# A change to a kernel

A Trainium2 kernel in raw Bass. Each change is traced through the code before it is run; then its result is given, and at the end why.

## The inputs

From the reference program:

~~~python
D_MODEL = 1024
BATCH = 1
SEQ = 2048
DEPTH = 1
N_MIXERS = 2
N_SSM_LAYERS = (DEPTH + N_MIXERS - 1) // N_MIXERS
N_ATTN_LAYERS = DEPTH // N_MIXERS
SSM_EXPAND = 2
SSM_D_INNER = SSM_EXPAND * D_MODEL
SSM_HEAD_DIM = 64
SSM_HEADS = SSM_D_INNER // SSM_HEAD_DIM
SSM_STATE = 128
SSM_GROUPS = 8
SSM_HEADS_PER_GROUP = SSM_HEADS // SSM_GROUPS
SSM_CONV = 4
SSM_CHUNK = 256
SSM_CONV_DIM = SSM_D_INNER + 2 * SSM_GROUPS * SSM_STATE
SSM_IN_DIM = SSM_D_INNER + SSM_CONV_DIM + SSM_HEADS
ATTN_HEADS = 16
ATTN_HEAD_DIM = D_MODEL // ATTN_HEADS
MOBA_BLOCK = 256
MOBA_TOPK = 3
Q_BLOCK = 128
N_EXPERTS = 32
N_EXPERT_GROUPS = 4
EXPERTS_PER_GROUP = N_EXPERTS // N_EXPERT_GROUPS
TOP_K = 2
D_EXPERT = 512
DEEPNORM_ALPHA = (2.0 * DEPTH) ** 0.25
DEEPNORM_BETA = (8.0 * DEPTH) ** -0.25
LN_EPS = 1e-5
RMS_EPS = 1e-5
NEG_INF = -1e30
kernel_name = "hybrid_ssd_moba_grouped_moe_deepnorm"
~~~

The reference program's inputs, by name, type and shape:

~~~text
x: float32 [1, 2048, 1024]
c: float32 [1, 1024]
w_ada: float32 [1, 1024, 6144]
b_ada: float32 [1, 6144]
ln_g: float32 [1, 2, 1024]
ln_b: float32 [1, 2, 1024]
ssm_w_in: float32 [1, 1024, 6176]
ssm_conv_w: float32 [1, 4, 4096]
ssm_conv_b: float32 [1, 4096]
ssm_dt_bias: float32 [1, 32]
ssm_a_log: float32 [1, 32]
ssm_d: float32 [1, 32]
ssm_norm_w: float32 [1, 2048]
ssm_w_out: float32 [1, 2048, 1024]
attn_w_qkv: float32 [0, 1024, 3072]
attn_w_o: float32 [0, 1024, 1024]
w_router: float32 [1024, 32]
b_router: float32 [32]
moe_w_gate: float32 [1, 32, 1024, 512]
moe_w_up: float32 [1, 32, 1024, 512]
moe_w_down: float32 [1, 32, 512, 1024]
~~~

## The kernel

This version passes the check below. Parts that the changes do not touch are left out, as marked.

~~~python
from contextlib import ExitStack
import concourse.bass as bass
from concourse import mybir
F32 = mybir.dt.float32
F32R = mybir.dt.float32r
I32 = mybir.dt.int32
ALU = mybir.AluOpType
ACT = mybir.ActivationFunctionType
AX = mybir.AxisListType
P = 128
D = 1024
SEQ = 2048
KK = D // P
TT = SEQ // P
# ... lines 15 to 23 left out
SUBS = SPAN // P
# ... lines 25 to 29 left out
TAPS = 4
# ... lines 31 to 37 left out
EPS = 1e-5
# ... lines 39 to 42 left out
def in_loop(i, low=0, high=1 << 30):
    return not isinstance(i, int) or low <= i < high
def constants(nc, k, ctx):
    block = ctx.enter_context(nc.Block())
    @block.gpsimd
    def _(pool):
# ... lines 49 to 53 left out
        nc.gpsimd.memset(k.negh[:], -0.5).then_inc(k.const_set, 1)
        nc.gpsimd.iota(k.tidx_i[:], pattern=[[1, P]], base=0, channel_multiplier=0).then_inc(k.const_set, 1)
        nc.gpsimd.iota(k.tok_i[:], pattern=[[P, TT]], base=0, channel_multiplier=1).then_inc(k.const_set, 1)
        nc.gpsimd.memset(k.eps[:], EPS).then_inc(k.const_set, 1)
# ... lines 58 to 80 left out
def mixer_steps(nc, k):
    with ExitStack() as ctx:
        sb, ps, sem = k.makers(ctx)
# ... lines 84 to 97 left out
        with ExitStack() as early:
            first, _, _ = k.makers(early)
            wring = [first(f"w_ada_ring{n}", [P, D]) for n in range(KK)]
        hm.append(sb("hm1", [P, 2, KK, SPAN], F32R))
        zero = sb("zero_rows", [P, GW])
        with ExitStack() as early:
# ... lines 104 to 106 left out
            with ExitStack() as earlier:
                c_tanh = k.makers(earlier)[0]("c_tanh", [P, D])
# ... lines 109 to 127 left out
        with ExitStack() as early:
            first, _, _ = k.makers(early)
            nv, e, u = (first(n, [P, GROUPS, SUBS * RH]) for n in "nv e u".split())
            row_end = first("row_end", [P, 2, GROUPS, SUBS * RH])
            dtb, al = first("dtb", [P, HEADS]), first("al", [P, HEADS])
        wada, csr = sb("w_ada_part", [P, D]), sb("cs_row", [P, D])
# ... lines 134 to 139 left out
        small_in, bias_in, bias_one, slice_done, slice_added, wdt_hi_s, wdt_lo_s = (sem(n) for n in (
            "small_in bias_in bias_one slice_done slice_added wdt_hi_s wdt_lo_s").split())
        slice_in = [sem(f"slice_in{n}") for n in range(KK)]
        x_in = [sem(f"x_in{n}") for n in range(XR)]
        full, hm_hi, hm_lo, piece_dt, al_done, dts_done, dt_tr, par_done, v_done, chain, act_chain, ac_mm, end_mm = (
            sem(n) for n in ("full hm_hi hm_lo piece_dt al_done dts_done dt_tr par_done v_done chain act_chain ac_mm "
                             "end_mm").split())
        row_ready, row_out = sem("row_ready"), sem("row_out")
        piece_out = [sem(f"piece_out{n}") for n in range(HR)]
        saved = [sem(f"saved{n}") for n in range(2)]
# ... lines 150 to 156 left out
        def heads_of(row):
            return row[:].rearrange("p (g r) -> p g r", g=GROUPS).unsqueeze(2).to_broadcast([P, GROUPS, SUBS, RH])
        def pieces_at(j):
            return () if j < 4 else (2 * j - 8, 2 * j - 7) if j < 8 else (j,)
        w_in = [sem(f"w_in{r}") for r in range(RAW)]
        hm_in = [sem(f"hm_in{b}") for b in range(2)]
        y_stored = [sem(f"y_stored{h}") for h in range(2)]
        c_in, c_th, csr_done, ada_in, ada_done = (sem(n) for n in "c_in c_th csr_done ada_in ada_done".split())
        (w_hi_s, w_lo_s, ac_in, zero_set, zero_out, proj, pj_read, halo, tap, th_done, silu, zmm, zth_done, zs_done,
         xs_tr, b_tr, g_mm, ymm, stmm, yn_tr, xs_out, bs_out, yt_out, diff, seg, ex, gm_done, wt, stm_done, st_done,
         t1_done, y_done, yn_done, sq_done, xdt_done, xend_done, xd_done, y3, gt, ms_done, rs_done) = (
             sem(n) for n in (
                 "w_hi_s w_lo_s ac_in zero_set zero_out proj pj_read halo tap th_done silu zmm zth_done zs_done "
                 "xs_tr b_tr g_mm ymm stmm yn_tr xs_out bs_out yt_out diff seg ex gm_done wt stm_done st_done "
                 "t1_done y_done yn_done sq_done xdt_done xend_done xd_done y3 gt ms_done rs_done").split())
# ... lines 172 to 177 left out
        def cols(j, a=0, n=SUBS):
# ... lines 179 to 182 left out
        def _(sp):
# ... lines 184 to 197 left out
            def rows(i):
# ... lines 199 to 205 left out
                sp.dma_start(dec[:].rearrange("p n t -> p (n t)"),
                             k.acd.rearrange("(i n) t -> i (n t)", i=STEPS)[(i % SPANS) * GROUPS + i // SPANS]
                             .partition_broadcast(P)).then_inc(ac_in, 16)
# ... lines 209 to 213 left out
            def ada_load(n):
# ... lines 215 to 220 left out
                sp.dma_start(wada[:], k.d["w_ada_t"][2 * D + n * P:2 * D + (n + 1) * P, :]).then_inc(ada_in, 16)
            def clear(g):
                n = MAXT // 2 // GROUPS
                sp.dma_start(k.ysd[(MAXT // 2 + n * g) * P:(MAXT // 2 + n * g + n) * P, :]
                             .rearrange("(p t) (q n) -> p (t q) n", p=P, n=GW),
                             zero[:].unsqueeze(1).to_broadcast([P, n * D // GW, GW])).then_inc(zero_out, 16)
# ... lines 227 to 242 left out
            sp.dma_start(csr[:], k.d["c_row"][0].partition_broadcast(P)).then_inc(c_in, 16)
# ... lines 244 to 299 left out
        def _(pool):
            def products(j, h):
                part = cols(j, 2 * h, 2)
# ... lines 303 to 327 left out
            def root(j, h):
                part = slice(2 * h, 2 * h + 2)
                pool.wait_ge(sq_done, 4 * j + 2 * h + 2)
                nc.gpsimd.tensor_tensor(ms[:, part], ss[:, part], k.eps[:], ALU.add).then_inc(ms_done, 1)
                pool.wait_ge(ms_done, 2 * j + h + 1)
                nc.gpsimd.tensor_tensor(rs[:, part], ms[:, part], k.negh[:], ALU.pow).then_inc(rs_done, 1)
# ... lines 334 to 531 left out
        def _(act):
# ... lines 533 to 545 left out
            def out_proj(i, m):
# ... lines 547 to 553 left out
                nc.scalar.activation(cv[m % 2][:], pj[m % 2][:], ACT.Identity, bias=par[:, TAPS:TAPS + 1],
                                     scale=par[:, TAPS - 1:TAPS]).then_inc(pj_read, 1)
# ... lines 556 to 581 left out
            def squares(j, h):
                act.wait_ge(gt, 2 * j + h + 1)
                if j:
                    act.wait_ge(ms_done, 2 * j + h - 1)
                for a in range(2 * h, 2 * h + 2):
                    nc.scalar.activation(t1[h][:, a % 2], xw[:, a], ACT.Square, scale=0.5 * GW ** -0.5,
                                         accum_out=ss[:, a:a + 1]).then_inc(sq_done, 1)
            def gates(i, h):
# ... lines 590 to 592 left out
                nc.scalar.activation(zs[i % 2][:, 2 * h:2 * h + 2].rearrange("p a n -> p (a n)"), pz[:], ACT.Tanh,
                                     scale=0.5).then_inc(zth_done, 1)
            def hm_high(b, first, last):
                for p in range(KK * b + first, KK * b + last):
                    kk = p % KK
                    if b != 1:
                        act.wait_ge(x_in[p % XR], 16 * (p // XR + 1))
                        act.wait_ge(slice_added, KK if b else kk + 1)
                        nc.scalar.activation(xq[p % XR][:], xq[p % XR][:], ACT.Identity, bias=mcol[:, kk:kk + 1],
                                             scale=mcol[:, KK + kk:KK + kk + 1]).then_inc(full, 1)
# ... lines 603 to 629 left out
            act.dma_start(dtb[:], k.d["dt_bias"].partition_broadcast(P)).then_inc(small_in, 16)
            act.dma_start(al[:], k.d["a_log"].partition_broadcast(P)).then_inc(small_in, 16)
            act.dma_start(k.drow[:], k.d["d_skip"].partition_broadcast(P)).then_inc(small_in, 16)
            act.wait_ge(c_in, 16)
            nc.scalar.activation(c_tanh[:], csr[:], ACT.Tanh, scale=0.5).then_inc(c_th, 1)
# ... lines 635 to 669 left out
            for i in range(1, STEPS + 1):
# ... lines 671 to 700 left out
                if j >= 0:
                    squares(j, 0)
                if here:
                    gates(i, 0)
                if j >= 0:
                    squares(j, 1)
# ... lines 707 to 717 left out
        def _(dve):
# ... lines 719 to 743 left out
            def gate_by_sigmoid(i, m):
                dve.wait_ge(th_done, CONV * i + m + 1)
                dst = (bx, cx[i % 2], x0, x1)[m]
                nc.vector.scalar_tensor_tensor(out=dst[:], in0=dst[:], scalar=1.0, in1=cv[m % 2][:], op0=ALU.add,
# ... lines 748 to 753 left out
            def segments(i):
                dve.wait_ge(ac_in, 16 * (i + 1))
                nc.vector.tensor_tensor(dec[:], dec[:], k.tab[:, 1, cols(i)].unsqueeze(2)
# ... lines 757 to 786 left out
            def combine(j, h):
                dve.wait_ge(ymm, SUBS * j + 2 * h + 2)
                if j:
                    dve.wait_ge(sq_done, 4 * j + 2 * h - 2)
                nc.vector.tensor_tensor(heads(t1[h], 0), yx[:].rearrange("p (n q) -> p n q", q=HD),
                                        k.tab[:, 2, cols(j, 2 * h, 2)].unsqueeze(2).to_broadcast([P, 2 * RH, HD]),
# ... lines 793 to 796 left out
            def normed(j, h):
                dve.wait_ge(rs_done, 2 * j + h + 1)
                for a in range(2 * h, 2 * h + 2):
                    nc.vector.tensor_scalar(xw[:, a], xw[:, a], rs[:, a:a + 1], None, ALU.mult).then_inc(yn_done, 1)
            def ada(n):
                dve.wait_ge(ada_in, 16 * (n + 1))
                nc.vector.tensor_tensor_reduce(out=wada[:], in0=wada[:], in1=csr[:], scale=1.0, scalar=0.0,
                                               op0=ALU.mult, op1=ALU.add, accum_out=k.ada[:, n:n + 1]
# ... lines 805 to 810 left out
            def ada_slice(n):
# ... lines 812 to 814 left out
                nc.vector.tensor_tensor_reduce(out=w[:], in0=w[:], in1=csr[:], scale=1.0, scalar=0.0, op0=ALU.mult,
                                               op1=ALU.add, accum_out=mcol[:, col:col + 1]).then_inc(slice_done, 1)
# ... lines 817 to 934 left out
            for i in range(1, STEPS + 1):
# ... lines 936 to 984 left out
                if j >= 0:
                    state(SUBS * j + 3)
                    combine(j, 1)
                    normed(j, 0)
# ... lines 989 to 995 left out
                if j >= 0:
                    normed(j, 1)
# ... lines 998 to 1000 left out
def out_projection(nc, k, lgP, first):
    with ExitStack() as ctx:
        sb, ps, sem = k.makers(ctx)
        HALF = YTILES // 2
        AHEAD = 6
        w_hi, w_lo = sb("wo_hi", [P, YTILES, D], F32R), sb("wo_lo", [P, YTILES, D], F32R)
        yraw = sb("yraw", [P, HALF, P])
        with ExitStack() as early:
            wraw = [k.makers(early)[0](f"wo_raw{b}", [P, D]) for b in range(4)]
        (yhi1, ylo1), (yhi0, ylo0) = ([sb(f"{n}{b}", [P, YTILES, P], F32R) for n in ("yhi", "ylo")] for b in (1, 0))
        yhi, ylo = (yhi0, yhi1), (ylo0, ylo1)
        r, h2, h2t = sb("r", [P, D]), sb("h2", [P, D]), sb("h2t", [P, KK, P])
        wr = sb("w_router", [P, KK, EXPERTS])
        bst, mv, ve, nmr = sb("bst", [P, 2, 6]), sb("mv", [P, 2]), sb("ve", [P, 1]), sb("nmr", [P, 1])
        rstd = sb("rstd", [P, 1])
# ... lines 1016 to 1018 left out
        m1, m2 = (sb(n, [P, EARLY * EGROUPS]) for n in "m1 m2".split())
# ... lines 1020 to 1022 left out
        position, total = first
# ... lines 1024 to 1027 left out
        wo_in = [sem(f"wo_in{b}") for b in range(AHEAD)]
        (bias_in, wo_hi_done, wo_lo_done, cols_ready, rows_tr, rows_out, rows_set, row_in, mix) = (sem(n) for n in (
            "bias_in wo_hi_done wo_lo_done cols_ready rows_tr rows_out rows_set row_in mix").split())
        eq = flat[:, 0:NE]
        gs, gh, i1 = (flat[:, (2 * E + n * EGROUPS) * EARLY:(2 * E + (n + 1) * EGROUPS) * EARLY] for n in range(3))
        rb_in, p_ready, exp_done, eq_ready, pos_mm, chain = (sem(n) for n in (
            "rb_in p_ready exp_q eq_ready pos_mm chain_q").split())
        (y_in, wr_in, hi_done, lo_done, o_mm, t_done, r_done, bn_done, mv_done, ve_done, rstd_done, nmr_done,
         xn_done, xa_out, ha_done, h2_done, h2_out, tr_done, ht_done, lg_mm, xm_done, xa_done) = (sem(n) for n in (
             "y_in wr_in yhi_done ylo_done o_mm t_done r_done bn_done mv_done ve_done rstd_done nmr_done "
             "xn_done xa_out ha_done h2_done h2_out trh_done ht_done lg_mm xm_done xa_done").split())
        x_in = sem("xo_in")
        block = ctx.enter_context(nc.Block())
        def loop(eng, step, extra=0):
            step(0, 0)
            step(1, 1)
            with eng.Fori(1, TT // 2 - 1) as h:
                step(2 * h, 0)
                step(2 * h + 1, 1)
            for i in range(TT - 2, TT + extra):
                step(i, i % 2)
# ... lines 1049 to 1053 left out
        def _(sp):
# ... lines 1055 to 1058 left out
            def load_y(i, half):
                if half or in_loop(i, 1):
                    sp.wait_ge(lo_done, 2 * i + half)
                sp.dma_start(yraw[:], k.ytd[bass.ds(i, 1)].rearrange("a p m t -> (a p) m t")
                             [:, half * HALF:(half + 1) * HALF, :]).then_inc(y_in, 16)
            def step(i, b):
                if in_loop(i, 0, TT - 1):
                    load_y(i + 1, 0)
                if not in_loop(i, 1):
                    sp.wait_ge(wo_lo_done, YTILES)
                if in_loop(i, 1):
                    sp.wait_ge(xa_out, 16 * i)
                sp.dma_start(r[:], k.d["x"].rearrange("(a p) n -> a p n", p=P)[bass.ds(i, 1)]
                             .rearrange("a p n -> (a p) n")).then_inc(x_in, 16)
                if in_loop(i, 0, TT - 1):
                    load_y(i + 1, 1)
# ... lines 1075 to 1080 left out
            for row, src in ((k.a1, "ln_g"), (k.b1, "ln_b")):
                sp.dma_start(row[:], k.d[src][0].partition_broadcast(P)).then_inc(row_in, 16)
            sp.wait_ge(rows_out, 16)
            for row, n in ((k.g1, 0), (k.b2, 1), (k.a2, 2)):
                sp.dma_start(row[:], k.adad[n].partition_broadcast(P)).then_inc(row_in, 16)
            sp.dma_start(wr[:], k.d["w_router"].rearrange("(kk p) e -> p kk e", p=P)).then_inc(wr_in, 16)
            sp.dma_start(rb[:], k.d["b_router"].partition_broadcast(P)).then_inc(rb_in, 16)
            loop(sp, step)
        @block.gpsimd
        def _(pool):
            def step(i, b):
                pool.wait_ge(ve_done, i + 1)
                nc.gpsimd.tensor_tensor(rstd[:], ve[:], k.negh[:, 0:1], ALU.pow).then_inc(rstd_done, 1)
                pool.wait_ge(xn_done, i + 1)
                pool.wait_ge(ha_done, i + 1)
                nc.gpsimd.tensor_tensor(r[:], r[:], k.a1[:], ALU.mult).then_inc(xm_done, 1)
                pool.wait_ge(xm_done, i + 1)
                nc.gpsimd.tensor_tensor(r[:], r[:], k.b1[:], ALU.add).then_inc(xa_done, 1)
            loop(pool, step)
        @block.tensor
        def _(pe):
# ... lines 1102 to 1128 left out
            def logits(j):
# ... lines 1130 to 1134 left out
                for kk in range(KK):
                    mm = nc.tensor.matmul(lgP[:, bass.ds(j * EXPERTS, EXPERTS)], h2t[:, kk, :], wr[:, kk, :],
                                          start=kk == 0, stop=kk == KK - 1)
                mm.then_inc(lg_mm, 1)
            def step(i, b):
                here, before = in_loop(i, 0, TT), in_loop(i, 1, TT + 1)
                if not in_loop(i, 1):
                    first_products()
                    return
                if here:
                    pe.wait_ge(lo_done, 2 * (i + 1))
                    if in_loop(i, 2):
                        pe.wait_ge(t_done, 2 * (i - 1))
                    products(b, 0)
                if isinstance(i, int) and i == TT:
                    rank(0, EARLY)
                if before:
                    turn(i - 1)
                if here:
                    products(b, 1)
                if before:
                    logits(i - 1)
            def rank(t0, t1):
# ... lines 1158 to 1164 left out
                for t in range(t0, t1):
# ... lines 1166 to 1170 left out
                    mm = nc.tensor.matmul(total[:, 0:E], k.ones[:], part, start=t == 0, stop=t == TT - 1,
# ... lines 1172 to 1175 left out
            loop(pe, step, 1)
            rank(EARLY, TT)
        @block.scalar
        def _(act):
# ... lines 1180 to 1184 left out
            def split(i, b):
                if not in_loop(i, 2):
                    act.wait_ge(wo_lo_done, YTILES)
                for half in range(2):
                    split_half(i, b, half)
            def high_w(m):
                act.wait_ge(wo_in[m % AHEAD], 16 * (m // AHEAD + 1))
                nc.scalar.activation(w_hi[:, m, :], wraw[m % AHEAD], ACT.Copy, scale=k.nwcol[:, m:m + 1]
                                     ).then_inc(wo_hi_done, 1)
            def step(i, b):
                j = i - 1
                if in_loop(j, 0, TT):
                    act.wait_ge(nmr_done, j + 1)
                    nc.scalar.activation(r[:], r[:], ACT.Identity, bias=nmr[:], scale=rstd[:]).then_inc(xn_done, 1)
                    act.wait_ge(h2_done, j + 1)
                    if in_loop(j, 1, TT):
                        act.wait_ge(h2_out, 16 * j)
                    act.dma_start(k.h2d[bass.ds(j * P, P), :], h2[:]).then_inc(h2_out, 16)
                    if in_loop(j, 1, TT):
                        act.wait_ge(lg_mm, j)
                    for n in range(2):
                        act.wait_ge(tr_done, 2 * j + n + 1)
                        nc.scalar.copy(h2t[:, 4 * n:4 * n + 4, :].rearrange("p q t -> p (q t)"), tp[n][:]
                                       ).then_inc(ht_done, 1)
                    if isinstance(j, int) and j == TT - 1:
                        power(1, TT - EARLY)
                    act.wait_ge(xa_done, j + 1)
                    act.dma_start(k.xad[bass.ds(j, 1)].rearrange("a p n -> (a p) n"), r[:]).then_inc(xa_out, 16)
                if in_loop(i, 0, TT - 1):
                    split(i + 1, 1 - b)
                if isinstance(i, int) and i == TT - 2:
                    power(0, EARLY)
# ... lines 1217 to 1231 left out
            loop(act, step, 1)
# ... lines 1233 to 1235 left out
        def _(dve):
# ... lines 1237 to 1249 left out
            def mix_rows():
                dve.wait_ge(row_in, 16 * 5)
# ... lines 1252 to 1259 left out
            def tile(j, jb):
# ... lines 1261 to 1269 left out
                nc.vector.scalar_tensor_tensor(out=r[:], in0=r[:], scalar=ALPHA, in1=h2[:], op0=ALU.mult,
                                               op1=ALU.add).then_inc(r_done, 1)
                dve.wait_ge(r_done, j + 1)
                for n in range(2):
                    nc.vector.bn_stats(bst[:, n, :], r[:, n * 512:(n + 1) * 512]).then_inc(bn_done, 1)
                dve.wait_ge(bn_done, 2 * (j + 1))
                dve.sem_inc(k.passed, 1)
                nc.vector.bn_aggr(mv[:], bst[:].rearrange("p a b -> p (a b)")).then_inc(mv_done, 1)
                dve.wait_ge(mv_done, j + 1)
                nc.vector.tensor_scalar(ve[:], mv[:, 1:2], EPS, None, ALU.add).then_inc(ve_done, 1)
                dve.wait_ge(rstd_done, j + 1)
                nc.vector.scalar_tensor_tensor(out=nmr[:], in0=mv[:, 0:1], scalar=-1.0, in1=rstd[:], op0=ALU.mult,
                                               op1=ALU.mult).then_inc(nmr_done, 1)
# ... lines 1283 to 1286 left out
            def step(i, b):
                if in_loop(i, 1):
                    tile(i - 1, 1 - b)
                if in_loop(i, 0, TT - 1):
                    low(i + 1, 1 - b)
                if not in_loop(i, 1):
                    mix_rows()
                if isinstance(i, int) and i == TT - 2:
                    choose(0, 0, EARLY)
# ... lines 1296 to 1307 left out
            def first_max(values, m, n, w, idx, hot):
# ... lines 1309 to 1313 left out
                link(v.tensor_reduce(idx, c, AX.X, ALU.min))
                link(v.tensor_scalar(idx, idx, float(EPG), None, ALU.add))
                link(v.tensor_tensor(hot, along(k.tidx[:, 0:w], n, w), over(idx, n, w), ALU.is_equal))
            def choose(r, t0, n):
# ... lines 1318 to 1324 left out
                ga, gb = k.gate_a[:, t0:t0 + n], k.gate_b[:, t0:t0 + n]
# ... lines 1326 to 1345 left out
                for a, g in ((a1, ga), (a2, gb)):
                    link(v.tensor_tensor(a, a, hot, ALU.mult))
                    link(v.tensor_reduce(g, rows(a, EGROUPS), AX.X, ALU.add))
                link(v.tensor_tensor(s, ga, gb, ALU.add))
                link(v.reciprocal(s, s))
                for g in (ga, gb):
                    link(v.tensor_tensor(g, g, s, ALU.mult))
            dve.wait_ge(bias_in, 16)
            for cols, one in ((slice(0, KK), 1.0), (slice(KK, 2 * KK), 0.0), (slice(2 * KK, 4 * KK), 1.0)):
                nc.vector.scalar_tensor_tensor(out=k.ada[:, cols], in0=k.ada[:, cols], scalar=one,
                                               in1=adab[:, cols], op0=ALU.add, op1=ALU.add
# ... lines 1357 to 1363 left out
            loop(dve, step, 1)
            choose(1, EARLY, TT - EARLY)
            dve.wait_ge(pos_mm, 2)
def experts(nc, k, first):
    with ExitStack() as ctx:
        sb, ps, sem = k.makers(ctx)
# ... lines 1370 to 1375 left out
        ix = [sb(f"ix{b}", [P, 1], I32) for b in range(2)]
        xg = [sb(f"xg{b}", [P, D]) for b in range(2)]
# ... lines 1378 to 1380 left out
        ye = [sb(f"ye{b}", [P, D]) for b in range(2)]
        g2 = sb("g2", [P, D])
        E = EXPERTS
        nt_i, lp_i = sb("nt_i", [P, E], I32), sb("lp_i", [1, 1], I32)
        nt, end, base, cmp = (sb(n, [P, E]) for n in "nt end base cmp".split())
        slf, pf, tf = (sb(n, [P, 2 * TT]) for n in "slf pf tf".split())
        sl_i, p_i, t_i = (sb(n, [P, 2 * TT], I32) for n in "sl_i p_i t_i".split())
        tok1, before = sb("tok1", [P, TT]), sb("before", [P, 1])
# ... lines 1389 to 1393 left out
        position, total = first
        gp, up, hp = ps("gp_e", [P, 512]), ps("up_e", [P, 512]), ps("hp_e", [P, 512])
        yp = [ps(f"yp{n}", [P, 512]) for n in range(2)]
        ids_ready, ids_mm, lanes_done, marks_done, te_done, te_mm, table_ready, g2_in, chain = (sem(n) for n in (
            "ids_ready ids_mm lanes_done marks_done te_done te_mm table_ready g2_in chain_d").split())
        loaded = [sem(f"w_loaded{q}") for q in range(PIECES)]
        hi_done = [sem(f"w_hi_done{q}") for q in range(PIECES)]
        lo_done = [sem(f"w_lo_done{q}") for q in range(PIECES)]
        used = [sem(f"w_used{q}") for q in range(PIECES)]
        x_in = [sem(f"xg_in{b}") for b in range(2)]
        ye_out = [sem(f"ye_out{b}") for b in range(2)]
        (ix_ready, x_tr, xt_hi_done, xt_lo_done, th_done, a_done, h_done, h_tr, ht_hi_done, ht_lo_done, ye_done) = (
            sem(n) for n in ("ix_ready x_tr xt_hi_done xt_lo_done the_done a_done h_done h_tr ht_hi_done ht_lo_done "
                             "ye_done").split())
        block = ctx.enter_context(nc.Block())
        def loop(eng, step):
            eng.wait_ge(table_ready, 1)
            last = eng.value_load(k.last_pair[0:1, 0:1], min_val=TT - 1, max_val=MAXT // 2 - 1)
            step(0, 0)
            step(1, 1)
            with eng.Fori(1, last + 1) as q:
                step(2 * q, 0)
                step(2 * q + 1, 1)
            return last
        @block.sync
        def _(sp):
            def load(t, pieces):
                if in_loop(t, 1):
                    e = sp.value_load(k.tile_expert[0:1, bass.ds(t, 1)], min_val=0, max_val=EXPERTS - 1)
                    fresh = sp.value_load(k.fresh[0:1, bass.ds(t, 1)], min_val=0, max_val=1)
                else:
                    e = 0
                for q in pieces:
                    if q < GU:
                        w = k.d["w_gate" if q < 2 else "w_up"][bass.ds(e, 1)]
                        w = w.rearrange("e (kk p) f -> p (e kk) f", p=P)[:, (q % 2) * 4:(q % 2) * 4 + 4, :]
                    else:
                        w = k.d["w_down"][bass.ds(e, 1)]
                        w = w.rearrange("e (kk p) f -> p (e kk) f", p=P)[:, :, (q - GU) * 512:(q - GU + 1) * 512]
                    if in_loop(t, 1):
                        sp.wait_ge(lo_done[q], t)
                        sp.dma_start(raw[q][:], w, cond=fresh > 0).then_inc(loaded[q], 16)
                    else:
                        sp.dma_start(raw[q][:], w).then_inc(loaded[q], 16)
            def step(t, b):
                load(t + 1, range(GU))
                if in_loop(t, 1):
                    load(t, range(GU, PIECES))
            load(0, range(PIECES))
            sp.dma_start(g2[:], k.adad[3].partition_broadcast(P)).then_inc(g2_in, 16)
            sp.wait_ge(x_in[0], 16)
            loop(sp, step)
        def low_part(eng, v, q, t):
            if in_loop(t, 1):
                eng.wait_ge(used[q], t)
            eng.wait_ge(hi_done[q], t + 1)
            v.tensor_tensor(lo[q][:], raw[q][:], hi[q][:].bitcast(F32), ALU.subtract).then_inc(lo_done[q], 1)
        @block.gpsimd
        def _(pool):
            def fetch(t, b):
                if in_loop(t, 2):
                    pool.wait_ge(x_tr, 2 * (t - 1))
                    pool.sem_inc(k.passed, 1)
                nc.gpsimd.tensor_copy(ix[b][:], k.ids[:, bass.ds(t, 1)]).then_inc(ix_ready, 1)
                pool.wait_ge(ix_ready, t + 1)
                pool.sem_inc(k.passed, 1)
                nc.gpsimd.indirect_dma_start(out=xg[b][:], out_offset=None, in_=k.h2d[:],
                                             in_offset=bass.IndirectOffsetOnAxis(ap=ix[b][:], axis=0)
                                             ).then_inc(x_in[b], 16)
            def step(t, b):
                fetch(t + 2, b)
                low_part(pool, nc.gpsimd, 3, t + 1)
                if in_loop(t, 1):
                    low_part(pool, nc.gpsimd, 5, t)
            pool.wait_ge(ids_ready, 1)
            pool.sem_inc(k.passed, 1)
            fetch(0, 0)
            fetch(1, 1)
            low_part(pool, nc.gpsimd, 3, 0)
            low_part(pool, nc.gpsimd, 5, 0)
            last = loop(pool, step)
            for b in range(2):
                pool.wait_ge(x_in[b], 16 * (last + 2))
                pool.sem_inc(k.passed, 1)
        @block.tensor
        def _(pe):
# ... lines 1480 to 1504 left out
            def step(t, b):
                pe.wait_ge(xt_lo_done, 2 * (t + 1))
                if in_loop(t, 1):
                    pe.wait_ge(h_done, t)
                for q in range(GU):
                    pe.wait_ge(lo_done[q], t + 1)
                    products(gp if q < 2 else up, xt_hi, xt_lo, 4 * (q % 2), q, q % 2 == 0, q % 2 == 1)
                turn(t + 1, 1 - b)
                if in_loop(t, 1):
                    down(t - 1)
                pe.wait_ge(h_done, t + 1)
                if in_loop(t, 1):
                    pe.wait_ge(ht_lo_done, t)
                for q in range(FQ):
                    tr = nc.tensor.transpose(hp[:, q * P:(q + 1) * P], h[:, q * P:(q + 1) * P], k.ident[:])
                tr.then_inc(h_tr, 1)
# ... lines 1521 to 1533 left out
            last = loop(pe, step)
            down(2 * last + 1)
        @block.scalar
        def _(act):
# ... lines 1538 to 1549 left out
            def store(t, b):
                act.wait_ge(ye_done, 2 * (t + 1))
                act.dma_start(k.ysd[bass.ds(t * P, P), :], ye[b][:]).then_inc(ye_out[b], 16)
            def step(t, b):
                high_part(0, t + 1)
                act.wait_ge(used[1], t + 1)
                if in_loop(t, 1):
                    act.wait_ge(a_done, t)
                nc.scalar.activation(th[:], gp[:], ACT.Tanh, scale=0.5).then_inc(th_done, 1)
                for q in range(1, GU):
                    high_part(q, t + 1)
                xt_high(t + 1)
                if in_loop(t, 1):
                    high_part(GU, t)
                act.wait_ge(h_tr, t + 1)
                if in_loop(t, 1):
                    act.wait_ge(used[PIECES - 1], t)
                nc.scalar.activation(ht_hi[:].rearrange("p q t -> p (q t)"), hp[:], ACT.Copy, scale=0.5
                                     ).then_inc(ht_hi_done, 1)
                if in_loop(t, 1):
                    high_part(GU + 1, t)
                    store(t - 1, 1 - b)
# ... lines 1572 to 1574 left out
            last = loop(act, step)
            store(2 * last + 1, 1)
            for b in range(2):
                act.wait_ge(ye_out[b], 16 * (last + 1))
                act.sem_inc(k.passed, 1)
        @block.vector
        def _(dve):
# ... lines 1582 to 1595 left out
            def step(t, b):
                low_part(dve, nc.vector, 0, t + 1)
                dve.wait_ge(th_done, t + 1)
                if in_loop(t, 1):
                    dve.wait_ge(h_done, t)
                nc.vector.scalar_tensor_tensor(out=a[:], in0=th[:], scalar=1.0, in1=gp[:], op0=ALU.add,
                                               op1=ALU.mult).then_inc(a_done, 1)
                low_part(dve, nc.vector, 1, t + 1)
                low_part(dve, nc.vector, 2, t + 1)
                dve.wait_ge(a_done, t + 1)
                dve.wait_ge(used[GU - 1], t + 1)
                if in_loop(t, 1):
                    dve.wait_ge(h_tr, t)
                nc.vector.tensor_tensor(h[:], a[:], up[:], ALU.mult).then_inc(h_done, 1)
                xt_low(t + 1)
                if in_loop(t, 1):
                    result(t - 1, 1 - b, 0)
                low_part(dve, nc.vector, GU, t)
                if in_loop(t, 1):
                    result(t - 1, 1 - b, 1)
                dve.wait_ge(ht_hi_done, t + 1)
                if in_loop(t, 1):
                    dve.wait_ge(used[PIECES - 1], t)
                nc.vector.scalar_tensor_tensor(out=ht_lo[:].rearrange("p q t -> p (q t)"), in0=hp[:], scalar=0.5,
                                               in1=ht_hi[:].rearrange("p q t -> p (q t)").bitcast(F32),
                                               op0=ALU.mult, op1=ALU.subtract).then_inc(ht_lo_done, 1)
# ... lines 1622 to 1633 left out
            link(v.tensor_scalar(nt_i[:], total[:, 0:E], float(P - 1), None, ALU.add))
# ... lines 1635 to 1647 left out
            count[0] += 3
            dve.wait_ge(chain, count[0])
            v.tensor_copy(pf[:], p_i[:]).then_inc(chain, 1)
            v.tensor_copy(tf[:], t_i[:]).then_inc(chain, 1)
            count[0] += 2
            dve.wait_ge(chain, count[0])
            for c in range(2):
                own = slice(c * TT, (c + 1) * TT)
                link(v.tensor_tensor(marks[c][:], along(k.tidx[:, 0:NTAB], TT, NTAB), over(tf[:, own], TT, NTAB),
                                     ALU.is_equal))
                v.tensor_tensor(marks[c][:], marks[c][:], over(tok1[:], TT, NTAB), ALU.mult).then_inc(marks_done, 1)
                for n in range(2):
                    half = pf[:, c * TT + 8 * n:c * TT + 8 * n + 8]
                    v.tensor_tensor(lanes[c][n], along(k.tidx[:], 8, P), over(half, 8, P), ALU.is_equal
                                    ).then_inc(lanes_done, 1)
            link(v.tensor_scalar(cmp[:], end[:], k.tok[:, 0:1], None, ALU.is_le))
            link(v.tensor_reduce(te[:, 0:1], cmp[:], AX.X, ALU.add))
            link(v.tensor_scalar(before[:], k.tok[:, 0:1], -1.0, None, ALU.add))
            link(v.tensor_scalar(cmp[:], end[:], before[:], None, ALU.is_le))
            link(v.tensor_reduce(te[:, 1:2], cmp[:], AX.X, ALU.add))
            link(v.tensor_scalar(te[:], te[:], float(E - 1), None, ALU.min))
            v.tensor_tensor(te[:, 1:2], te[:, 0:1], te[:, 1:2], ALU.not_equal).then_inc(te_done, 1)
            link(v.tensor_scalar(lp_i[:], end[0:1, E - 1:E], -1.0, None, ALU.add))
            link(v.tensor_scalar(k.last_pair[0:1, :], lp_i[:], 1, None, ALU.arith_shift_right))
            low_part(dve, nc.vector, 0, 0)
            low_part(dve, nc.vector, 1, 0)
            dve.wait_ge(ids_mm, 1)
            v.tensor_scalar(k.ids[:], yp[0][:, 0:NTAB], -1.0, 0.0, ALU.add, ALU.max).then_inc(ids_ready, 1)
            dve.wait_ge(te_mm, 1)
            link(v.tensor_copy(k.tile_expert[0:1, :], yp[1][0:1, 0:NTAB]))
            v.tensor_copy(k.fresh[0:1, :], yp[1][0:1, P:P + NTAB]).then_inc(table_ready, 1)
            xt_low(0)
            low_part(dve, nc.vector, 2, 0)
            for c, slots in enumerate((k.slot_a, k.slot_b)):
                link(v.tensor_copy(slots[:], sl_i[:, c * TT:(c + 1) * TT]))
            dve.wait_ge(g2_in, 16)
            last = loop(dve, step)
            for n in range(2):
                result(2 * last + 1, 1, n)
# ... lines 1687 to 1818 stand in the diff
        self.used, self.semaphores = [], ctx
        def scratch(name, shape, dt=F32):
            return nc.dram_tensor(name, shape, dt, kind="Internal").ap()
        self.hmd = scratch("hm_parts", (SPANS, P, 2 * KK * SPAN))
        self.acd = scratch("acum_rows", (TT * HEADS, P))
        self.ytd = scratch("y_t", (TT, P, YTILES, P))
        self.xad = scratch("alpha_x1", (TT, P, D))
        self.h2d = scratch("hm2", (SEQ, D))
        self.adad = scratch("ada_rows_d", (4, D))
        self.ysd = scratch("expert_out", (MAXT * P, D))
        sb, _, sem = self.makers(ctx)
        self.ident = sb("ident", [P, P])
        self.ones = sb("ones", [P, P])
        self.mask = sb("mask", [P, P])
        self.last_row = sb("last_row", [P, P])
        self.below = sb("below", [P, P])
        self.negh = sb("negh", [P, 2])
        self.eps = sb("eps", [P, 2])
        self.tidx = sb("tidx", [P, P])
        self.tok = sb("tok", [P, TT])
        self.tidx_i = sb("tidx_i", [P, P], I32)
        self.tok_i = sb("tok_i", [P, TT], I32)
        self.ada = sb("ada_cols", [P, 4 * KK])
        self.par = sb("par", [P, GROUPS, CONV * (TAPS + 1)])
        self.drow = sb("drow", [P, HEADS])
        self.nwcol = sb("nwcol", [P, YTILES])
        self.const_set = sem("const_set")
        self.passed = sem("passed")
    def later(self):
        sb, _, _ = self.makers(self.ctx)
        self.oh1, self.oh2 = sb("oh1", [P, TT * EXPERTS]), sb("oh2", [P, TT * EXPERTS])
        self.gate_a, self.gate_b = sb("gate_a", [P, TT]), sb("gate_b", [P, TT])
        self.slot_a, self.slot_b = sb("slot_a", [P, TT], I32), sb("slot_b", [P, TT], I32)
        self.tile_expert = sb("tile_expert", [P, NTAB], I32)
        self.fresh = sb("fresh", [P, NTAB], I32)
        self.last_pair = sb("last_pair", [P, 1], I32)
        self.ids = sb("ids", [P, NTAB], I32)
    def makers(self, ctx):
        nc = self.nc
        return (lambda name, shape, dt=F32: ctx.enter_context(nc.sbuf_tensor(name, shape, dt)),
                lambda name, shape: ctx.enter_context(nc.psum_tensor(name, shape, F32)),
# ... lines 1860 to 1863 left out
def program(nc, d, out, stop=9):
    with ExitStack() as ctx:
# ... lines 1866 to 1874 left out
        if stop > 1:
            with ExitStack() as ctx2:
                sb, ps, _ = k.makers(ctx2)
                first = [ps(f"op0{n}", [P, 512]) for n in range(2)]
                with ExitStack() as ctx3:
                    sb, ps, _ = k.makers(ctx3)
                    lgP = ps("lgP", [P, TT * EXPERTS])
                    k.g1, k.a1, k.b1, k.a2, k.b2 = (sb(n, [P, D]) for n in "g1 a1 b1 a2 b2".split())
# ... lines 1883 to 1888 left out
def laid_out(inputs):
# ... lines 1890 to 1897 left out
    r = {
        "x": a["x"][0], "x_t": a["x"][0].T, "w_ada_t": a["w_ada"][0].T, "c_row": a["c"],
        "b_ada_cols": a["b_ada"][0].reshape(6 * KK, P).T,
        "ln_g": a["ln_g"][0], "ln_b": a["ln_b"][0], "w_in": a["ssm_w_in"][0], "conv_par": par,
# ... lines 1902 to 1907 left out
def kernel(**inputs):
# ... lines 1909 to 1916 left out
    out = nc.dram_tensor("out", (SEQ, D), F32, kind="ExternalOutput").ap()
    program(nc, d, out)
    r = _run(nc, [arrays], core_ids=[0])
    return _np.asarray(r.results[0]["out"]).reshape(1, SEQ, D)
~~~

## The check

Each version is built for the chip and then run in the instruction-level simulator with its race detector on. The run must end, and the outputs must be finite and agree with the reference within bounds. A version can fail by a data race, a semaphore race, a deadlock, NaN or inf, wrong values, a read of memory that it has not written, or a refusal by the build. The simulator fills memory that was never written with NaN and refuses most reads of bytes that still belong to an earlier tile.

## Change 1, to the kernel above

~~~diff
--- before.py
+++ after.py
@@ -1687,132 +1687,122 @@
 def output(nc, k, out):
     with ExitStack() as ctx:
         sb, ps, sem = k.makers(ctx)
-        R = 4
+        R = 8
         lng, lnb = (sb(n, [P, D]) for n in "lng2 lnb2".split())
-        ia, ib = [sb(f"ia{s}", [P, 1], I32) for s in range(R)], [sb(f"ib{s}", [P, 1], I32) for s in range(R)]
-        ga, gb = [sb(f"ga{s}", [P, 1]) for s in range(R)], [sb(f"gb{s}", [P, 1]) for s in range(R)]
-        ya, yb = [sb(f"ya{s}", [P, D]) for s in range(R)], [sb(f"yb{s}", [P, D]) for s in range(R)]
-        xa = [sb(f"xa{s}", [P, D]) for s in range(R)]
-        m, r, o = ([sb(f"{n}{b}", [P, D]) for b in range(2)] for n in ("m_", "r_", "o_"))
-        bst, mv, ve, nmr = sb("bst2", [P, 2, 6]), sb("mv2", [P, 2]), sb("ve2", [P, 1]), sb("nmr2", [P, 1])
-        rstd = sb("rstd2", [P, 1])
-        (row_in, cols, mg_done, ms_done, r_done, bn_done, mv_done, ve_done,
-         rstd_done, nmr_done, n_done, og_done, o_done) = (sem(n) for n in (
-             "row_in cols mg_done msum_done r2_done bn2 mv2s ve2s rstd2s nmr2s "
-             "n_done og_done o_done").split())
+        ya, yb, xa = ([sb(f"{n}{s}", [P, D]) for s in range(R)] for n in ("ya", "yb", "xa"))
+        r, o = ([sb(f"{n}{b}", [P, D]) for b in range(2)] for n in ("r_", "o_"))
+        sq = sb("sq2", [P, D])
+        total, nmean, spread, rstd = ([sb(f"{n}{b}", [P, 1]) for b in range(2)] for n in (
+            "sum2", "nmean", "spread", "rstd2"))
+        ve = sb("ve2", [P, 1])
+        (row_in, mg_done, ms_done, r_done, nm_done, sq_done, ve_done, rstd_done, og_done, o_done) = (
+            sem(n) for n in ("row_in mg_done msum_done r2_done nm_done sq2_done ve2s rstd2s og_done o_done").split())
         ya_in, yb_in, xa_in = ([sem(f"{n}{s}") for s in range(R)] for n in ("ya_in", "yb_in", "xa_in"))
         stored = [sem(f"stored{b}") for b in range(2)]
         block = ctx.enter_context(nc.Block())
-        def loop(eng, step, extra=0):
-            for i in range(R):
-                step(i, i)
-            with eng.Fori(1, TT // R - 1) as q:
-                for s in range(R):
-                    step(R * q + s, s)
-            for i in range(TT - R, TT + extra):
-                step(i, i % R)
         @block.sync
         def _(sp):
-            for row, src in ((lng, k.d["ln_g"][1]), (lnb, k.d["ln_b"][1])):
-                sp.dma_start(row[:], src.partition_broadcast(P)).then_inc(row_in, 16)
-            def load(i, s):
-                if in_loop(i, R):
+            def load(i):
+                if i >= R:
                     sp.wait_ge(r_done, i - R + 1)
-                sp.dma_start(xa[s][:], k.xad[bass.ds(i, 1)].rearrange("a p n -> (a p) n")).then_inc(xa_in[s], 16)
-            def step(i, s):
-                if in_loop(i, 1):
-                    sp.wait_ge(o_done, i)
-                    b = (s - 1) % 2
-                    sp.dma_start(out[bass.ds((i - 1) * P, P), :], o[b][:]).then_inc(stored[b], 16)
-                if in_loop(i, 0, TT - R + 1):
-                    load(i + R - 1, (s + R - 1) % R)
-            for i in range(R - 1):
-                load(i, i)
-            loop(sp, step, 1)
+                sp.dma_start(xa[i % R][:], k.xad[i]).then_inc(xa_in[i % R], 16)
+            for i in range(R):
+                load(i)
+                if i == 1:
+                    for row, src in ((lng, k.d["ln_g"][1]), (lnb, k.d["ln_b"][1])):
+                        sp.dma_start(row[:], src.partition_broadcast(P)).then_inc(row_in, 16)
+            for i in range(TT):
+                sp.wait_ge(o_done, i + 1)
+                sp.dma_start(out[i * P:(i + 1) * P, :], o[i % 2][:]).then_inc(stored[i % 2], 16)
+                if i + R < TT:
+                    load(i + R)
             for b in range(2):
                 sp.wait_ge(stored[b], 16 * TT // 2)
         @block.gpsimd
         def _(pool):
-            def fetch(i, s):
-                if in_loop(i, R):
+            def fetch(i):
+                if i >= R:
                     pool.wait_ge(ms_done, i - R + 1)
                     pool.sem_inc(k.passed, 1)
-                for dst, src in ((ia, k.slot_a), (ib, k.slot_b), (ga, k.gate_a), (gb, k.gate_b)):
-                    nc.gpsimd.tensor_copy(dst[s][:], src[:, bass.ds(i, 1)]).then_inc(cols, 1)
-                pool.wait_ge(cols, 4 * (i + 1))
-                pool.sem_inc(k.passed, 1)
-                for idx, y, arrived in ((ia, ya, ya_in), (ib, yb, yb_in)):
-                    nc.gpsimd.indirect_dma_start(out=y[s][:], out_offset=None, in_=k.ysd[:],
-                                                 in_offset=bass.IndirectOffsetOnAxis(ap=idx[s][:], axis=0)
-                                                 ).then_inc(arrived[s], 16)
-            def step(i, s):
-                if in_loop(i, 1):
-                    pool.wait_ge(ve_done, i)
-                    if in_loop(i, 2):
-                        pool.wait_ge(n_done, i - 1)
-                    nc.gpsimd.tensor_tensor(rstd[:], ve[:], k.negh[:, 0:1], ALU.pow).then_inc(rstd_done, 1)
-                if in_loop(i, 0, TT - R + 1):
-                    fetch(i + R - 1, (s + R - 1) % R)
-            for i in range(R - 1):
-                fetch(i, i)
-            loop(pool, step, 1)
+                for slots, y, arrived in ((k.slot_a, ya, ya_in), (k.slot_b, yb, yb_in)):
+                    nc.gpsimd.indirect_dma_start(out=y[i % R][:], out_offset=None, in_=k.ysd[:],
+                                                 in_offset=bass.IndirectOffsetOnAxis(ap=slots[:, i:i + 1], axis=0)
+                                                 ).then_inc(arrived[i % R], 16)
+            for i in range(R):
+                fetch(i)
+            for i in range(TT):
+                pool.wait_ge(ve_done, i + 1)
+                if i >= 2:
+                    pool.wait_ge(o_done, i - 1)
+                nc.gpsimd.tensor_tensor(rstd[i % 2][:], ve[:], k.negh[:, 0:1], ALU.pow).then_inc(rstd_done, 1)
+                if i + R < TT:
+                    fetch(i + R)
         @block.scalar
         def _(act):
-            def step(i, s):
-                b = s % 2
-                if in_loop(i, 0, TT):
-                    act.wait_ge(ya_in[s], 16 * (i // R + 1))
-                    act.wait_ge(cols, 4 * (i + 1))
-                    if in_loop(i, 2):
-                        act.wait_ge(r_done, i - 1)
-                    nc.scalar.activation(m[b][:], ya[s][:], ACT.Copy, scale=ga[s][:]).then_inc(mg_done, 1)
-                if in_loop(i, 1):
-                    act.wait_ge(nmr_done, i)
-                    nc.scalar.activation(r[1 - b][:], r[1 - b][:], ACT.Identity, bias=nmr[:], scale=rstd[:]
-                                         ).then_inc(n_done, 1)
-            loop(act, step, 1)
+            def scaled(i):
+                s = i % R
+                act.wait_ge(ya_in[s], 16 * (i // R + 1))
+                nc.scalar.activation(ya[s][:], ya[s][:], ACT.Copy, scale=k.gate_a[:, i:i + 1]).then_inc(mg_done, 1)
+            def squares(i):
+                act.wait_ge(nm_done, i + 1)
+                if i >= 1:
+                    act.wait_ge(sq_done, i)
+                if i >= 2:
+                    act.wait_ge(ve_done, i - 1)
+                nc.scalar.activation(sq[:], r[i % 2][:], ACT.Square, bias=nmean[i % 2][:],
+                                     accum_out=spread[i % 2][:]).then_inc(sq_done, 1)
+            scaled(0)
+            for i in range(TT):
+                if i + 1 < TT:
+                    scaled(i + 1)
+                squares(i)
         @block.vector
         def _(dve):
+            def experts_summed(i):
+                s = i % R
+                dve.wait_ge(mg_done, i + 1)
+                dve.wait_ge(yb_in[s], 16 * (i // R + 1))
+                nc.vector.scalar_tensor_tensor(out=ya[s][:], in0=yb[s][:], scalar=k.gate_b[:, i:i + 1], in1=ya[s][:],
+                                               op0=ALU.mult, op1=ALU.add).then_inc(ms_done, 1)
+            def summed(i):
+                s, b = i % R, i % 2
+                dve.wait_ge(ms_done, i + 1)
+                dve.wait_ge(xa_in[s], 16 * (i // R + 1))
+                if i >= 2:
+                    dve.wait_ge(og_done, i - 1)
+                    dve.wait_ge(nm_done, i - 1)
+                nc.vector.tensor_tensor_reduce(out=r[b][:], in0=ya[s][:], in1=xa[s][:], scale=1.0, scalar=0.0,
+                                               op0=ALU.add, op1=ALU.add, accum_out=total[b][:]).then_inc(r_done, 1)
+                dve.wait_ge(r_done, i + 1)
+                nc.vector.tensor_scalar(nmean[b][:], total[b][:], -1.0 / D, None, ALU.mult).then_inc(nm_done, 1)
+            def variance(i):
+                dve.wait_ge(sq_done, i + 1)
+                if i:
+                    dve.wait_ge(rstd_done, i)
+                nc.vector.tensor_scalar(ve[:], spread[i % 2][:], 1.0 / D, EPS, ALU.mult, ALU.add).then_inc(ve_done, 1)
+            def normed(i):
+                b = i % 2
+                dve.wait_ge(nm_done, i + 1)
+                if i >= 2:
+                    dve.wait_ge(stored[b], 16 * (i // 2))
+                nc.vector.scalar_tensor_tensor(out=o[b][:], in0=r[b][:], scalar=nmean[b][:], in1=lng[:], op0=ALU.add,
+                                               op1=ALU.mult).then_inc(og_done, 1)
+            def finished(i):
+                dve.wait_ge(og_done, i + 1)
+                dve.wait_ge(rstd_done, i + 1)
+                nc.vector.scalar_tensor_tensor(out=o[i % 2][:], in0=o[i % 2][:], scalar=rstd[i % 2][:], in1=lnb[:],
+                                               op0=ALU.mult, op1=ALU.add).then_inc(o_done, 1)
+            experts_summed(0)
+            summed(0)
             dve.wait_ge(row_in, 32)
-            def step(i, s):
-                b = s % 2
-                if in_loop(i, 0, TT):
-                    dve.wait_ge(mg_done, i + 1)
-                    dve.wait_ge(yb_in[s], 16 * (i // R + 1))
-                    nc.vector.scalar_tensor_tensor(out=m[b][:], in0=yb[s][:], scalar=gb[s][:], in1=m[b][:],
-                                                   op0=ALU.mult, op1=ALU.add).then_inc(ms_done, 1)
-                if in_loop(i, 1):
-                    dve.wait_ge(rstd_done, i)
-                    if in_loop(i, 2):
-                        dve.wait_ge(n_done, i - 1)
-                    nc.vector.scalar_tensor_tensor(out=nmr[:], in0=mv[:, 0:1], scalar=-1.0, in1=rstd[:],
-                                                   op0=ALU.mult, op1=ALU.mult).then_inc(nmr_done, 1)
-                if in_loop(i, 0, TT):
-                    dve.wait_ge(ms_done, i + 1)
-                    dve.wait_ge(xa_in[s], 16 * (i // R + 1))
-                    if in_loop(i, 2):
-                        dve.wait_ge(og_done, i - 1)
-                    nc.vector.tensor_tensor(r[b][:], m[b][:], xa[s][:], ALU.add).then_inc(r_done, 1)
-                    dve.wait_ge(r_done, i + 1)
-                    if in_loop(i, 1):
-                        dve.wait_ge(mv_done, i)
-                    for n in range(2):
-                        nc.vector.bn_stats(bst[:, n, :], r[b][:, n * 512:(n + 1) * 512]).then_inc(bn_done, 1)
-                    dve.wait_ge(bn_done, 2 * (i + 1))
-                    if in_loop(i, 1):
-                        dve.wait_ge(nmr_done, i)
-                    dve.sem_inc(k.passed, 1)
-                    nc.vector.bn_aggr(mv[:], bst[:].rearrange("p a b -> p (a b)")).then_inc(mv_done, 1)
-                    dve.wait_ge(mv_done, i + 1)
-                    nc.vector.tensor_scalar(ve[:], mv[:, 1:2], EPS, None, ALU.add).then_inc(ve_done, 1)
-                if in_loop(i, 1):
-                    dve.wait_ge(n_done, i)
-                    if in_loop(i, 3):
-                        dve.wait_ge(stored[1 - b], 16 * ((i - 1) // 2))
-                    nc.vector.tensor_tensor(o[1 - b][:], r[1 - b][:], lng[:], ALU.mult).then_inc(og_done, 1)
-                    dve.wait_ge(og_done, i)
-                    nc.vector.tensor_tensor(o[1 - b][:], o[1 - b][:], lnb[:], ALU.add).then_inc(o_done, 1)
-            loop(dve, step, 1)
+            for i in range(TT):
+                normed(i)
+                if i + 1 < TT:
+                    experts_summed(i + 1)
+                variance(i)
+                if i + 1 < TT:
+                    summed(i + 1)
+                finished(i)
 class Kit:
     def __init__(self, nc, d, ctx):
         self.nc, self.d, self.ctx = nc, d, ctx
~~~

### Trace

1. The diff in order, all in `output`.
 - `R` goes from 4 to 8. The rings `ya`, `yb`, `xa` now have 8 slots each, and `ia/ib/ga/gb` and `m_` go.
 - The `bn_stats` buffers give way to `sq`, double `sum2`/`nmean`/`spread`/`rstd2` and single `ve2`.
 - Semaphores: `cols`, `bn_done`, `mv_done`, `nmr_done` and `n_done` go, while `nm_done` and `sq_done` arrive. `ya_in`, `yb_in`, `xa_in` grow to 8 each.
 - `Fori` becomes a static `range(TT)`.
 - sync: `load(i)` and stores.
 - gpsimd: gathers indexed directly by `slots[:, i:i+1]`, plus `pow`.
 - scalar: `scaled` in place in `ya`, plus `squares`.
 - vector: `experts_summed`, `summed`, `normed`, `variance`, `finished`.

2. Space. The rings take 24 x 4 KiB = 96 KiB, `lng/lnb` 8, `r/o` 16 and `sq` 4, giving 124 KiB against about 80 before. The visible persistent tensors (seven [P,P] tiles, `oh1/oh2` at 2 KiB each, small rows) are some 10 to 15 KiB. The Trainium skill's SBUF page gives about 208 KiB usable, so the total is far below the limit.

3. Semaphores. The new count is 10 + 24 + 2 = 36; the old was 13 + 12 + 2 = 27. Does the extra 9 exceed the 256 on the core, of which some are reserved? If names were held through all phases, the visible lists come to roughly 94 + 44 + 48 + 36, near 222, plus a few. That stays below the 256 on the core, of which some are reserved, and the release policy stands in lines left out.

4. Ring reuse of `ya`. `fetch(i)` waits only `ms_done >= i - R + 1`, yet `ya[s]` now holds the sum that `summed` reads later. Can the gather for tile 8 overwrite `ya[0]` while `summed(0)` reads it? `fetch(8)` is issued in the gpsimd trip i=0 after `pool.wait_ge(ve_done, 1)`. `variance(0)` waits `sq_done >= 1`, `squares(0)` waits `nm_done >= 1`, and the nmean instruction follows `dve.wait_ge(r_done, 1)`. So the read in `summed(0)` is complete. At trip 7, `fetch(15)` writes slot 7 after `ve_done >= 8`, hence after `r_done >= 8`. The chain closes it, not the `ms_done` wait.

5. `yb[s]` is read by `experts_summed`, whose completion is `ms_done`. `fetch(8)` waits 1 and `fetch(15)` waits 8, which matches. `xa[s]` is read by `summed`; `load(8)` waits `r_done >= 1` and `load(15)` waits 8. Closed.

6. Completion counts. `ya_in[0]` reaches 16 with tile 0 and 32 with tile 8. Can tile 8 fill a wait meant for tile 0? The scalar engine has passed its wait before `mg_done`, which precedes `ms_done` and the re-issue. `yb_in` and `xa_in` are passed before `ms_done` and `r_done`. `row_in` is waited at the full 32. `stored[b]`: the store of tile 2 follows `o_done >= 3`, which follows `normed(2)` waiting `stored[0] >= 16`; tile 15 waits 112. The final wait is 16*16//2 = 128, eight stores per buffer. One DMA per semaphore is in flight, as the DMA page of the Trainium skill asks.

7. In-place `ya`. `scaled(i)` writes after the gather's full 16. `experts_summed(i)` waits `mg_done >= i+1`; `summed(i)` waits `ms_done >= i+1`. Same-engine Vector read-after-write needs a semaphore by the skill, and here it has one.

8. `r[b]`, `total[b]`, `nmean[b]` on reuse, at `summed(2)`. `og_done >= 1` covers the read of `r[0]` and `nmean[0]` in `normed(0)`, and `nm_done >= 1` covers `total[0]`. Is `squares(0)` finished with `r[0]`? `variance(0)` waited `sq_done >= 1` in trip 0, and `summed(2)` comes in trip 1. For tile 15, `variance(13)` waited `sq_done >= 14` before. `finished` does not read `r` or `nmean`. Closed.

9. `sq` and `spread`. `squares(i)` waits `sq_done >= i` for the rewrite of `sq`, and `ve_done >= i-1` for the read by `variance(i-2)` of the same `spread`. At i=15 that is 14, tile 13. `accum_out` is used the same way in mixer `squares`, from `xw` with a scale; the bias here is a [P,1] fp32 operand, which an ACTIVATE takes.

10. `ve` is single. `variance(i)` waits `rstd_done >= i`, so the `pow` of tile i-1 has read it. `rstd[b]`: `pow(i)` waits `o_done >= i-1`, the completion of `finished(i-2)`. `finished(i)` waits `rstd_done >= i+1`. Closed.

11. `o[b]`. `normed(2)` waits `stored[0] >= 16`, `normed(3)` waits `stored[1] >= 16`. `finished(i)` waits `og_done >= i+1`. Sync stores after `o_done >= i+1`.

12. Deadlock? Vector trip i: `normed(i)` needs the store of i-2, issued after `o_done >= i-1`, which trip i-2 gave. `experts_summed(i+1)` needs `scaled(i+1)`, which scalar issues before `squares(i)`. `scaled(8)` needs `fetch(8)`, issued in gpsimd trip 0 after `variance(0)`, seven Vector trips earlier. `variance(i)` needs `squares(i)`, whose `nm_done >= i+1` came from `summed(i)` one trip before. `finished(i)` needs `pow(i)`, which needs `ve_done >= i+1` just issued and `o_done >= i-1`. Sync in trip 0 waits `o_done >= 1` with eight loads ahead. The last trip skips the i+1 calls on scalar and Vector. No cycle.

13. The gather's index is `slots[:, i:i+1]`, an int32 [P,1] column of a [P,16] tile. `slot_a/slot_b` are filled in `experts` by `v.tensor_copy(slots[:], sl_i...)` in an earlier block. One element per partition at a 4-byte multiple keeps the partition in dim 0. The removed `cols` wait guarded only the copies. The first gather has no wait before it in the block; `ysd` stores were waited by scalar on `ye_out` before its block ended, and how blocks are joined is left out but unchanged. The gates are read directly as per-partition scalars, legal on both engines.

14. `tensor_tensor_reduce` with `op0=ALU.add`: the kernel otherwise uses mult there with the same scale, scalar and accumulator arguments. All operands are fp32 in SBUF starting at partition 0, so neither the quadrant rule nor the low-precision question bites. The Trainium skill does not say that add is excluded.

15. Values. `nmean` = -sum/1024. `squares` sums (r - mean)^2, `ve` = spread/1024 + EPS, and `pow` with -0.5 gives rstd. The output is ((r - mean)*g)*rstd + b, the same LayerNorm as before. Centring before squaring avoids cancellation.

16. Weighing. The riskiest new access is the gather into `ya[i % R]` guarded on its face only by `ms_done`; `pool.wait_ge(ve_done, i + 1)` before `fetch(i + R)` closes it through `sq_done`, `nm_done` and `r_done`. What remains are builder matters: the strided index column, the add form of the reduce, and the semaphore total. None shows a fault in the printed lines, so a pass is expected.

Verdict before the run: it passes the check (chance of passing: 86 in 100).

### Result

The version passed the check. It also gave the right result on a Trainium2 chip.

## Why change 1 passed

A near version failed with a data race:

~~~text
RaceCondition: Single-core race (core 0)
READ(nmean0) without proper synchronization with prior op WRITE(nmean0) which is DVE instruction #2541, but this READ is only synchronized with DVE instructions through #2540.
Prior Instruction I-20520 : DVE TensorScalarPtr wait:S[r2_done]>=1 out=[dt.float32@nmean0_set:[[1, 128], [1, 1]]] in=[dt.float32@sum20_set:[[1, 128], [1, 1]], -0.0009765625] op0=AluOpType.mult reverse0=False op1=AluOpType.bypass reverse1=False apply_transpose=False is_tensor_scalar_addr=False is_scalar_tensor_tensor=False is_tensor_tensor_scan=False negate_second_output=False  update:S[nm_done]++1
[cut]
~~~

From that version to this one:

~~~diff
--- before.py
+++ after.py
@@ -1759,10 +1759,12 @@
         @block.vector
         def _(dve):
-            def summed(i):
-                s, b = i % R, i % 2
+            def experts_summed(i):
+                s = i % R
                 dve.wait_ge(mg_done, i + 1)
                 dve.wait_ge(yb_in[s], 16 * (i // R + 1))
                 nc.vector.scalar_tensor_tensor(out=ya[s][:], in0=yb[s][:], scalar=k.gate_b[:, i:i + 1], in1=ya[s][:],
                                                op0=ALU.mult, op1=ALU.add).then_inc(ms_done, 1)
+            def summed(i):
+                s, b = i % R, i % 2
                 dve.wait_ge(ms_done, i + 1)
                 dve.wait_ge(xa_in[s], 16 * (i // R + 1))
@@ -1781,4 +1783,5 @@
             def normed(i):
                 b = i % 2
+                dve.wait_ge(nm_done, i + 1)
                 if i >= 2:
                     dve.wait_ge(stored[b], 16 * (i // 2))
@@ -1790,4 +1793,5 @@
                 nc.vector.scalar_tensor_tensor(out=o[i % 2][:], in0=o[i % 2][:], scalar=rstd[i % 2][:], in1=lnb[:],
                                                op0=ALU.mult, op1=ALU.add).then_inc(o_done, 1)
+            experts_summed(0)
             summed(0)
             dve.wait_ge(row_in, 32)
@@ -1795,8 +1799,8 @@
                 normed(i)
                 if i + 1 < TT:
-                    variance(i)
+                    experts_summed(i + 1)
+                variance(i)
+                if i + 1 < TT:
                     summed(i + 1)
-                else:
-                    variance(i)
                 finished(i)
 class Kit:
~~~

The easiest place to break is the `[P, 1]` value `nmean[b]`. `summed(i)` writes it with an increment of `nm_done`, and `normed(i)` reads it on the same Vector queue as its per-partition `scalar`. For tile 0 only `dve.wait_ge(row_in, 32)` stands between them, and that orders no Vector write. The line that keeps it right is `dve.wait_ge(nm_done, i + 1)` in `normed`.

The near version lacks that line. Its message names the write: `wait:S[r2_done]>=1`, output `nmean0`, input `sum20`, update `nm_done`, which is `summed(0)`. The read was synchronized only through #2540, one short of #2541. The reader is not named; it is likely `normed(0)`, since `squares(0)` waits on `nm_done`.

The near diff's other edits split off `experts_summed` and reorder it with `variance`. They put nothing between `summed(0)` and `normed(0)`, so they cannot cure this pair.

The rule comes from the message and from the Trainium skill's VectorE page: a same-engine read-after-write needs a semaphore, and a `[P,1]` statistic used as the next operation's scalar was measured stale. The near version on a chip: not run.

The ring reuse is closed separately, through `ve_done`, `sq_done`, `nm_done` and `r_done`.

The trace in hindsight. The forecast was right. Steps 4 to 12 carried it, but the `nmean` write-then-read in `normed` was never tested. Step 8 closed only its reuse, and step 7 applied the same-engine rule only to `ya`. Step 16 called the gather into `ya` riskiest, and its chain does hold.

Step 6 is false: "One DMA per semaphore is in flight". `row_in` takes two DMAs at once; the wait at the full 32 makes that safe.

Step 3's 94 rests on ring sizes left out. Step 13 leaves the joining of blocks open. The pass settles that the build accepts the semaphore total, the column index and the `add` form of the reduce.

To carry over. When a Vector instruction is added whose per-partition scalar was written by a preceding Vector instruction, look before the read for a wait that covers that writer, on its own semaphore or through a chain behind it, or for an explicit drain. A wait on an earlier Vector result, or on a DMA like `row_in` here, does not order the pair.
